# A change to a kernel

A Trainium2 kernel in Tile. Each change is traced through the code before it is run; then its result is given, and at the end why.

## The reference

~~~python
import jax, jax.numpy as jnp
from jax import lax
import numpy as np
D_MODEL = 1024
BATCH = 1
SEQ = 512
DEPTH = 2
N_MIXERS = 2
FOURIER_GROUPS = 4
FOURIER_GROUP_DIM = D_MODEL // FOURIER_GROUPS
RET_HEADS = 4
RET_QK_DIM = D_MODEL // RET_HEADS
RET_V_DIM = 2 * RET_QK_DIM
RET_CHUNK = 128
ROPE_BASE = 10000.0
D_FF = -(-8 * D_MODEL // (3 * 256)) * 256
EPS = 1e-6
kernel_name = "hybrid_fourier_retention_adaln_encoder"
def rmsnorm(x, g):
    xf = x.astype(jnp.float32)
    y = xf * lax.rsqrt(jnp.mean(xf * xf, axis=-1, keepdims=True) + EPS)
    return (y * g.astype(jnp.float32)).astype(x.dtype)
def modulate(h, shift, scale):
    return h * (1.0 + scale[:, None, :]) + shift[:, None, :]
def fourier_mixer(h, w_o):
    B, S, D = h.shape
    hg = h.astype(jnp.float32).reshape(B, S, FOURIER_GROUPS, FOURIER_GROUP_DIM)
    f = jnp.fft.fftn(hg, axes=(1, 3), norm="ortho").real.astype(h.dtype)
    return f.reshape(B, S, D) @ w_o
def rotary(x, pos):
    half = x.shape[-1] // 2
    inv_freq = ROPE_BASE ** (-jnp.arange(half, dtype=jnp.float32) / half)
    ang = pos[:, None] * inv_freq[None, :]
    cos, sin = jnp.cos(ang), jnp.sin(ang)
    x1, x2 = x[..., :half], x[..., half:]
    return jnp.concatenate([x1 * cos - x2 * sin, x1 * sin + x2 * cos], axis=-1)
def chunk_retention(q, k, v, log_gamma, inclusive):
    B, H, S, dk = q.shape
    dv = v.shape[-1]
    C = RET_CHUNK
    N = S // C
    to_chunks = lambda a: jnp.moveaxis(a.reshape(B, H, N, C, a.shape[-1]), 2, 0)
    qc, kc, vc = to_chunks(q), to_chunks(k), to_chunks(v)
    t = jnp.arange(C)
    diff = t[:, None] - t[None, :]
    mask = (diff >= 0) if inclusive else (diff > 0)
    lg = log_gamma.astype(jnp.float32)[:, None, None]
    dmask = jnp.where(mask, jnp.exp(jnp.where(mask, diff, 0).astype(jnp.float32) * lg), 0.0)
    tf = t.astype(jnp.float32)[None, :, None]
    q_decay = jnp.exp((tf + 1.0) * lg)
    k_decay = jnp.exp((C - 1.0 - tf) * lg)
    chunk_decay = jnp.exp(C * lg)
    def step(R, xs):
        qb, kb, vb = xs
        scores = jnp.einsum('bhtd,bhsd->bhts', qb, kb) * dmask
        inner = jnp.einsum('bhts,bhsv->bhtv', scores, vb)
        cross = jnp.einsum('bhtd,bhdv->bhtv', qb, R) * q_decay
        R = R * chunk_decay + jnp.einsum('bhsd,bhsv->bhdv', kb * k_decay, vb)
        return R, inner + cross
    R0 = jnp.zeros((B, H, dk, dv), jnp.float32)
    _, out = lax.scan(step, R0, (qc, kc, vc))
    return jnp.moveaxis(out, 0, 2).reshape(B, H, S, dv)
def retention_mixer(h, w_in, w_out, log_g_fwd, log_g_bwd):
    B, S, _ = h.shape
    H, dk, dv = RET_HEADS, RET_QK_DIM, RET_V_DIM
    proj = h @ w_in
    q, k, v, g = jnp.split(proj, [H * dk, 2 * H * dk, 2 * H * dk + H * dv], axis=-1)
    heads = lambda a, d: a.astype(jnp.float32).reshape(B, S, H, d).transpose(0, 2, 1, 3)
    pos = jnp.arange(S, dtype=jnp.float32)
    q = rotary(heads(q, dk), pos)
    k = rotary(heads(k, dk), pos) * (dk ** -0.5)
    v = heads(v, dv)
    y_fwd = chunk_retention(q, k, v, log_g_fwd, True)
    flip = lambda a: jnp.flip(a, axis=2)
    y_bwd = flip(chunk_retention(flip(q), flip(k), flip(v), log_g_bwd, False))
    y = y_fwd + y_bwd
    mu = jnp.mean(y, axis=-1, keepdims=True)
    var = jnp.mean(jnp.square(y - mu), axis=-1, keepdims=True)
    y = (y - mu) * lax.rsqrt(var + EPS)
    y = y.transpose(0, 2, 1, 3).reshape(B, S, H * dv).astype(h.dtype)
    return (jax.nn.silu(g) * y) @ w_out
def swiglu(h, w_in, w_out):
    gate, up = jnp.split(h @ w_in, 2, axis=-1)
    return (jax.nn.silu(gate) * up) @ w_out
def setup_inputs(seed: int = 0) -> dict:
    key = jax.random.key(seed)
    ks = jax.random.split(key, 14)
    D, F = D_MODEL, D_FF
    n_four = len(range(0, DEPTH, N_MIXERS))
    n_ret = len(range(1, DEPTH, N_MIXERS))
    ret_in_w = 2 * RET_HEADS * RET_QK_DIM + 2 * RET_HEADS * RET_V_DIM
    ret_v_w = RET_HEADS * RET_V_DIM
    nrm = lambda k, shape, s: jax.random.normal(k, shape, jnp.float32) * s
    return {
        "x": nrm(ks[0], (BATCH, SEQ, D), 1.0),
        "c": nrm(ks[1], (BATCH, D), 1.0),
        "w_ada": nrm(ks[2], (DEPTH, D, 6 * D), 0.5 * D ** -0.5),
        "b_ada": nrm(ks[3], (DEPTH, 6 * D), 0.01),
        "norm_mix_g": 1.0 + nrm(ks[4], (DEPTH, D), 0.02),
        "norm_ffn_g": 1.0 + nrm(ks[5], (DEPTH, D), 0.02),
        "w_fourier_out": nrm(ks[6], (n_four, D, D), D ** -0.5),
        "w_ret_in": nrm(ks[7], (n_ret, D, ret_in_w), D ** -0.5),
        "w_ret_out": nrm(ks[8], (n_ret, ret_v_w, D), ret_v_w ** -0.5),
        "w_ffn_in": nrm(ks[9], (DEPTH, D, 2 * F), D ** -0.5),
        "w_ffn_out": nrm(ks[10], (DEPTH, F, D), F ** -0.5),
        "final_norm_g": 1.0 + nrm(ks[11], (D,), 0.02),
        "w_ada_final": nrm(ks[12], (D, 2 * D), 0.5 * D ** -0.5),
        "b_ada_final": nrm(ks[13], (2 * D,), 0.01),
    }
def reference(x, c, w_ada, b_ada, norm_mix_g, norm_ffn_g, w_fourier_out, w_ret_in, w_ret_out,
              w_ffn_in, w_ffn_out, final_norm_g, w_ada_final, b_ada_final):
    hidx = jnp.arange(RET_HEADS, dtype=jnp.float32)
    log_g_fwd = jnp.log1p(-jnp.exp2(-5.0 - hidx))
    log_g_bwd = jnp.flip(log_g_fwd)
    c_act = jax.nn.silu(c)
    for i in range(DEPTH):
        mod = c_act @ w_ada[i] + b_ada[i]
        sh1, sc1, g1, sh2, sc2, g2 = jnp.split(mod, 6, axis=-1)
        h = modulate(rmsnorm(x, norm_mix_g[i]), sh1, sc1)
        j = i // N_MIXERS
        if i % N_MIXERS == 0:
            m = fourier_mixer(h, w_fourier_out[j])
        else:
            m = retention_mixer(h, w_ret_in[j], w_ret_out[j], log_g_fwd, log_g_bwd)
        x = x + g1[:, None, :] * m
        h = modulate(rmsnorm(x, norm_ffn_g[i]), sh2, sc2)
        x = x + g2[:, None, :] * swiglu(h, w_ffn_in[i], w_ffn_out[i])
    shf, scf = jnp.split(c_act @ w_ada_final + b_ada_final, 2, axis=-1)
    return modulate(rmsnorm(x, final_norm_g), shf, scf)
_drawn_inputs = setup_inputs
def setup_inputs(seed=0):
    import zlib
    import numpy as np
    out = dict(_drawn_inputs(seed))
    spreads = {}
    factors = {'b_ada': 3.445,
     'norm_mix_g': 6.683,
     'norm_ffn_g': 6.915,
     'final_norm_g': 2.977,
     'b_ada_final': 4.284}
    for name, (base, spread) in spreads.items():
        noise = np.random.default_rng([zlib.crc32(name.encode()), seed]).standard_normal(out[name].shape)
        drawn = base * np.exp(spread * noise) if base else spread * noise
        out[name] = __import__('jax').numpy.asarray(drawn.astype(out[name].dtype))
    for name, factor in factors.items():
        out[name] = (out[name] * factor).astype(out[name].dtype)
    return out
~~~

## The kernel

This version passes the check below. Parts that the changes do not touch are left out, as marked.

~~~python
import math
from contextlib import ExitStack
import numpy as np
import concourse.bass as bass
import concourse.tile as tile
from concourse import mybir
from concourse._compat import with_exitstack
from concourse.masks import make_identity
F32 = mybir.dt.float32
F32R = mybir.dt.float32r
I32 = mybir.dt.int32
AF = mybir.ActivationFunctionType
ALU = mybir.AluOpType
P = 128
D = 1024
S = 512
DEPTH = 2
H = 4
DK = 256
DV = 512
FF = 2816
EPS = 1e-6
NT = S // P
ND = D // P
UNITS = FF // 256
FFN_SUPER = [(0, 3), (3, 2), (5, 2), (7, 2), (9, 2)]
FFN_AFTER = {3: [0], 5: [1], 7: [2], 10: [3, 4]}
# ... lines 28 to 35 stand in the diff
        plan[name] = (w, layer, k0, nk, c0, nc)
    for n in range(2):
        for kp in range(4):
            put(("wo", n, kp), "w_fourier_out", 0, 2 * kp, 2, 512 * n, 512)
    for i in range(DEPTH):
# ... lines 41 to 46 left out
        for ch in range(6):
            for q in range(ND):
                put(("ada", i, ch, q), "w_ada", i, None, None, 1024 * ch + P * q, P)
    for ch in range(2):
# ... lines 51 to 62 left out
def _packed(inputs):
    parts, where = {}, {}
    for name, (w, layer, k0, nk, c0, nc) in _plan().items():
        src = inputs[w] if layer is None else inputs[w][layer]
# ... lines 67 to 74 left out
def _tables():
# ... lines 76 to 81 left out
    scale = 1.0 / math.sqrt(S * g)
    ch = np.concatenate([np.cos(ang) * scale, np.sin(ang) * scale], axis=1)
    half = DK // 2
# ... lines 85 to 87 left out
    rot = np.concatenate([np.cos(a), np.sin(a)], axis=1)
# ... lines 89 to 104 left out
def trunk(ctx, tc, A, where, out):
    nc = tc.nc
    pool = lambda name, bufs, **kw: ctx.enter_context(tc.tile_pool(name=name, bufs=bufs, **kw))
    const = pool("const", 1)
# ... lines 109 to 116 left out
    small = pool("small", 2)
    psum = pool("psum", 8, space=bass.MemoryType.PSUM)
    RS = -8192.0
    def ps():
        return psum.tile([P, 512], F32, name="ps")
    def t2k():
        return tmp.tile([P, 512], F32, name="t2k")
    def t4k(dtype=F32):
        return big.tile([P, D], dtype, name="t4k")
    def held(tag, dtype=F32R):
        return hpool.tile([P, D], dtype, name=tag)
    def tok(m):
        return slice(m * P, (m + 1) * P)
    def half(n):
        return slice(n * 512, (n + 1) * 512)
    def f32(ap):
        return ap.bitcast(F32)
    def k2(t):
        return t.rearrange("p (k c) -> p k c", k=2)
    def k4(t):
        return t.rearrange("p (k c) -> p k c", k=4)
    def split(dst_h, dst_l, src, low=None):
        nc.scalar.copy(out=dst_h, in_=src)
        (low or nc.vector).tensor_tensor(out=dst_l, in0=src, in1=f32(dst_h), op=ALU.subtract)
    def mm3(o, a, b, first, last, **kw):
        (ah, al), (bh, bl) = a, b
# ... lines 143 to 175 stand in the diff
    nc.scalar.activation(out=warm, in_=warm, func=AF.Silu)
    make_identity(nc, ident)
    program = []
    def add(fn, *needs):
        program.append((needs, fn))
    steps, at, fresh = [], {}, []
    state = {"step": 0, "load": 0, "piece": 0}
    loads, ready, mods, low_on, opening, wide = {}, {}, {}, {}, set(), set()
    def pieces_of(step):
        if step[0] == "ada" or len(step) != 5:
            return [step]
        kind, i, u, tag, _ = step
        if (kind, i, u) in opening:
# ... lines 189 to 203 left out
    def high_low(raw, on=None):
        h = highs.tile([P, D], F32R, name="high")
        low = lows.tile([P, D], F32R, name="low")
        split(h, low, raw, on)
        return h, low
    def use_next():
# ... lines 210 to 220 left out
        else:
            h, low = (k2(t) for t in high_low(loads.pop(step), on=low_on.get(step)))
            ready[step] = [(h[:, k, :], low[:, k, :]) for k in range(2)]
    def combined(step):
        kind, i, u, tag, _ = step
        r = lambda k, s: loads[kind, i, u, k, s]
        def minus(dst, p, q, eng=nc.gpsimd):
# ... lines 228 to 239 left out
        elif tag == "6":
            t2 = comb.tile([P, D], F32, name="t2")
# ... lines 242 to 249 left out
    def settle(key):
        last = at["ada", *key, ND - 1]
        while state["step"] <= last:
            use_next()
    def run():
        for needs, fn in program:
            if needs:
                upto = max(at[n] for n in needs) + 1 + LOOK
                while state["step"] < min(upto, len(steps)):
                    use_next()
            fn(*[ready.pop(n) for n in needs])
    def conditioning(step, t):
        _, i, ch, q = step
        n = i * 6 + ch
        if q == 0:
            mods[i, ch] = const.tile([P, ND], F32, name=f"mod{n}")
        v = mods[i, ch]
        nc.vector.scalar_tensor_tensor(
            out=t, in0=t, scalar=1.0, in1=c_act, op0=ALU.mult, op1=ALU.mult, accum_out=v[:, q : q + 1]
        )
# ... lines 270 to 473 stand in the diff
                for k in range(2):
# ... lines 475 to 480 stand in the diff
                for i in range(2):
                    g, s = (j + i) // 2, hs + i * P
                    for k in range(2):
                        nc.tensor.matmul(
                            o[:, i * hs : (i + 1) * hs], ch[:, k, s : s + P], a[g][:, k, hs:S], start=k == 0, stop=k == 1
                        )
                nc.scalar.copy(out=sq[j // 4][:, j % 4 : j % 4 + 2, :], in_=o.rearrange("p (j t) -> p j t", t=hs))
            for t in sq:
                nc.gpsimd.memset(t[:, :, 0:1], 0.0)
            settle((0, 0))
            for g in range(4):
                nc.vector.scalar_tensor_tensor(
                    out=a[g][:, :, 0], in0=mods[0, 0][:, 2 * g : 2 * g + 2], scalar=float(S), in1=a[g][:, :, 0],
                    op0=ALU.mult, op1=ALU.add,
                )
            whole = None
            for j in range(ND):
# ... lines 498 to 502 left out
                if j < 4:
                    parts = k2(held(f"a{j + 10}"))
                    t = t2k()
                else:
                    if j % 2 == 0:
                        whole = k2(held(f"a{j // 2 + 2}", F32))
                    t = whole[:, j % 2, :]
                nc.vector.tensor_tensor(out=t[:, 0:hs], in0=pc[:, 0:hs], in1=q, op=ALU.subtract)
                nc.vector.tensor_tensor(
                    out=t[:, hs + 1 : S], in0=pc[:, hs - 1 : 0 : -1], in1=q[:, hs - 1 : 0 : -1], op=ALU.add
                )
                nc.scalar.copy(out=t[:, hs : hs + 1], in_=pc[:, hs : hs + 1])
                if j < 4:
                    split(parts[:, 0, :], parts[:, 1, :], t)
                    f.append((parts[:, 0, :], parts[:, 1, :]))
                else:
                    f.append((t,))
        add(front)
        names = [[("wo", n, kp) for kp in range(4)] for n in range(2)]
# ... lines 522 to 530 stand in the diff
        def p(self, tag):
            add(lambda w: self.product(tag, w), (*self.key, tag, 0))
        def ps(self, tags):
            for tag in tags:
                self.p(tag)
        def product(self, tag, w):
            norm = made["norm"]
            if tag in "127":
                self.__dict__["xwz"["127".index(tag)]] = ps()
            o = {"1": "x", "2": "w", "6": "x", "7": "z", "5": "x", "3": "x", "4": "z"}[tag]
            o = self.__dict__[o]
            for j in range(2):
                for k in range(4):
                    a = [t[:, k, tok(j) if self.turned else slice(0, 256)] for t in norm.op(tag)]
# ... lines 545 to 551 left out
            plus = {"2": "c11", "5": "c22", "4": "c21"}
            with tc.high_priority(offset=URGENT):
                if tag in copies:
                    t = t2k()
                    nc.scalar.copy(out=t, in_=o)
                    self.__dict__[copies[tag]] = t
                if tag in plus:
                    t = self.__dict__[plus[tag]]
                    nc.vector.tensor_tensor(out=t, in0=t, in1=self.z if tag == "5" else o, op=ALU.add)
            if tag in "2534":
                t, c, done = {"2": (0, 0, "c11"), "5": (1, 1, "c22"), "3": (0, 1, "x"), "4": (1, 0, "c21")}[tag]
# ... lines 563 to 582 stand in the diff
        c = {}
        def quarter(t, s, a, in_psum):
            if s == 0:
                nc.scalar.activation(out=a, in_=a, func=AF.Silu)
# ... lines 587 to 590 left out
            if t == 0:
                c["hid"] = k2(t4k(F32R)), k2(t4k(F32R))
            h, low = c["hid"]
            sl = slice(t * 256, (t + 1) * 256)
            nc.vector.tensor_tensor(out=sg, in0=up, in1=sg, op=ALU.mult)
            split(h[:, :, sl], low[:, :, sl], k2(sg))
            if t == 1:
                hid.extend((h[:, j, :], low[:, j, :]) for j in range(2))
        return quarter
    def ffn(i, following):
        hid, tail = [], []
        units = [Unit("fi", i, u, swiglu(hid)) for u in range(UNITS)]
        def drain():
            if tail:
                tail.pop(0)()
        def out_of(s):
# ... lines 607 to 618 stand in the diff
            if n == 2:
                u.p("7")
                drain()
# ... lines 622 to 624 left out
            elif n > 2:
# ... lines 626 to 629 left out
                u.ps("675")
            tail.extend([lambda u=u: u.p("3"), lambda u=u: u.p("4")])
            for s in FFN_AFTER.get(n, []):
                out_of(s)
    def retention(i, following):
        r, tail, banks = {}, [], {}
        turns = lambda h, *ms: add(lambda: [turn(m, h) for m in ms])
# ... lines 637 to 648 stand in the diff
            nc.sync.dma_start(out=r["mask"][:, 0:MASK_W], in_=A["t_mask"][:, h * MASK_W : (h + 1) * MASK_W])
        def rotary():
            new = {}
            def quarter(t, s, a, in_psum):
                if s not in new:
                    new[s] = r["qk"[s]] = k2(t4k(F32R)), k2(t4k(F32R))
                hi, lo = new[s]
                sl = slice(t * 256, (t + 1) * 256)
                u, v = t2k(), t2k()
                nc.vector.tensor_tensor(out=k2(u), in0=k2(a), in1=r["rot"][:, :, sl], op=ALU.mult)
                nc.vector.tensor_tensor(out=k2(v), in0=k2(a), in1=r["rot"][:, ::-1, sl], op=ALU.mult)
                nc.vector.tensor_tensor(out=u[:, 0:256], in0=u[:, 0:256], in1=u[:, 256:512], op=ALU.subtract)
                nc.vector.tensor_tensor(out=u[:, 256:512], in0=v[:, 0:256], in1=v[:, 256:512], op=ALU.add)
                split(hi[:, :, sl], lo[:, :, sl], k2(u))
            return quarter
        def values_in():
            new = {}
            def quarter(t, s, a, in_psum):
# ... lines 667 to 669 left out
                sl = slice(s * 256, (s + 1) * 256)
# ... lines 671 to 684 left out
        def scores(st):
            sc = ps()
# ... lines 687 to 695 left out
        def values():
            y = [ps() for _ in range(NT)]
            for st in range(NT):
                p = r.pop(("p", st))
                vh, vl = r["v", st // 2]
                for m in range(NT):
                    mm3(
                        y[m], (p[:, 0, tok(m)], p[:, 1, tok(m)]), (vh[:, st % 2, :], vl[:, st % 2, :]), st == 0, st == NT - 1
                    )
                if st + 2 < NT:
                    scores(st + 2)
            r["yn"] = [k2(spot(3 + n)) for n in range(2)]
            for m in range(NT):
                st6 = small.tile([P, 6], F32, name="st6")
                mv = small.tile([P, 2], F32, name="mv")
                sc = small.tile([P, 1], F32, name="gn_scale")
# ... lines 712 to 718 stand in the diff
                    out=r["yn"][m // 2][:, m % 2, :], in_=y[m], func=AF.Identity, scale=sc, bias=sh
                )
            if "early" in r:
                times(*r.pop("early"))
        def turn(m, h):
            o = ps()
            for k in range(4):
                nc.tensor.transpose(o[:, tok(k)], r["yn"][m // 2][:, m % 2, tok(k)], ident)
            if h < H - 1:
                if m == 0:
                    r["z", h] = scratch.tile([P, 4, S], F32, name=f"z{h}")
                t = t2k()
                nc.scalar.copy(out=t, in_=o)
                nc.sync.dma_start(out=r["z", h][:, :, tok(m)], in_=k4(t))
                return
            if m == 0:
                r["z"] = [(k2(t4k(F32R)), k2(t4k(F32R))) for _ in range(2)]
            for k in range(2):
                zh, zl = r["z"][k]
                split(zh[:, :, tok(m)], zl[:, :, tok(m)], k2(o[:, k * 256 : (k + 1) * 256]))
        def load_z(h, tags):
            parts = [k2(held(t) if tags else t4k(F32R)) for t in tags or range(4)]
            r["zz", h] = [parts[0:2], parts[2:4]]
            for k in range(4):
                t = t2k()
                nc.sync.dma_start(out=t, in_=r["z", h][:, k, :])
                zh, zl = r["zz", h][k // 2]
                split(zh[:, k % 2, :], zl[:, k % 2, :], t)
# ... lines 747 to 769 stand in the diff
                v = unit("v", h)
                v.p("1")
                drain()
                v.p("2")
                drain()
                add(lambda h=h: load_mask(h))
                v.ps("675")
                later(v)
            else:
                add(lambda: load_mask(0))
            add(lambda: scores(0))
            drain()
            add(lambda: scores(1))
            drain()
            add(values)
# ... lines 785 to 791 stand in the diff
                qk.p("1")
                drain()
                qk.p("2")
# ... lines 795 to 801 left out
        add(lambda: load_z(0, None))
        g.ps("12")
        add(lambda: load_z(1, ["a0", "a7", "a1", "a8"]))
        g.ps("67")
        add(lambda: load_z(2, ["a2", "a9", "a4", "a11"]))
# ... lines 807 to 810 left out
        g.p("4")
        out_piece(1, 0, 0)
        turns(H - 1, 0, 1)
# ... lines 814 to 831 stand in the diff
        start = len(program)
        fn(*args)
        return [n for needs, _ in program[start:] for n in needs]
    def mix(blocks, extra, skip, every):
        order = list(blocks[:skip])
        for n, b in enumerate(blocks[skip:]):
            if extra and n % every == 0:
                order.append(extra.pop(0))
            order.append(b)
        assert not extra
        return order
# ... lines 843 to 856 stand in the diff
def kernel(**inputs):
    import concourse.bacc as bacc
    from concourse.bass_utils import run_bass_kernel_spmd
    inputs = {k: np.asarray(v) for k, v in inputs.items()}
    arrays, where = _packed(inputs)
    f32 = np.float32
    def cols(v):
        return np.ascontiguousarray(v.reshape(ND, P).T)
# ... lines 865 to 877 stand in the diff
    for name, a in arrays.items():
# ... lines 879 to 886 stand in the diff
~~~

## The check

Each version is built for the chip and then run in the instruction-level simulator with its race detector on. The run must end, and the outputs must be finite and agree with the reference within bounds. A version can fail by a data race, a semaphore race, a deadlock, NaN or inf, wrong values, a read of memory that it has not written, or a refusal by the build. The simulator fills memory that was never written with NaN and refuses most reads of bytes that still belong to an earlier tile. Tile gives a tile its slot at its first write; tiles of one tag take their slots in the order in which the code first writes them, while other ready work may be reordered; a deadlock over slots is found when the kernel is built. The race detector takes semaphore waits and drains, with what follows from them, as order. Queue order serves between TensorE's matmuls and transposes, except in the row-tile case below; on another engine it does not order a compute instruction's write after an earlier compute instruction's read, whatever the distance. It also counts as data races, when nothing orders them, two engines on one PSUM bank and 32-partition quadrant, reads included; two matmuls from different row tiles of one tiling mode into one bank and quadrant; and two Pool instructions in which different Q7 cores both read or both write the same 16 partitions, the cores being counted from each operand's start partition. A wait on an engine's compute instruction covers its earlier compute instructions. Most reads of SBUF or PSUM bytes last written under another tensor's name are refused, padding included.

## Change 1, to the kernel above

~~~diff
--- before.py
+++ after.py
@@ -28,8 +28,9 @@
 MASK_W = 896
 LOOK = 4
 LOADS = 4
+SUMS = 2
+SCALE = 4
 URGENT = 500
-TURNS = {(2, 1, 0): 0, (3, 0, 2): 1}
 def _plan():
     plan = {}
     def put(name, w, layer, k0, nk, c0, nc):
@@ -143,33 +144,39 @@
         nc.tensor.matmul(o, ah, bh, start=first, stop=False, **kw)
         nc.tensor.matmul(o, ah, bl, start=False, stop=False, **kw)
         nc.tensor.matmul(o, al, bh, start=False, stop=last, **kw)
-    def rsqrt_of(v, scale, plus=EPS):
-        y = small.tile([P, 1], F32, name="rs_y")
-        m = small.tile([P, 1], F32, name="rs_m")
-        u = small.tile([P, 1], F32, name="rs_u")
-        nc.vector.tensor_scalar(out=m, in0=v, scalar1=scale, scalar2=plus, op0=ALU.mult, op1=ALU.add)
-        nc.vector.tensor_scalar(
-            out=y.bitcast(I32), in0=m.bitcast(I32), scalar1=-0.5, scalar2=float(0x5F3759DF), op0=ALU.mult, op1=ALU.add
-        )
+    def rsqrt_of(columns):
+        ys = [small.tile([P, 1], F32, name=f"rs_y{n}") for n in range(len(columns))]
+        us = [small.tile([P, 1], F32, name=f"rs_u{n}") for n in range(len(columns))]
+        every = list(zip(columns, ys, us))
+        for m, y, u in every:
+            nc.vector.tensor_scalar(
+                out=y.bitcast(I32), in0=m.bitcast(I32), scalar1=-0.5, scalar2=float(0x5F3759DF),
+                op0=ALU.mult, op1=ALU.add,
+            )
         s = 1.0
         for _ in range(3):
-            nc.vector.scalar_tensor_tensor(out=u, in0=y, scalar=m, in1=y, op0=ALU.mult, op1=ALU.mult)
-            nc.vector.scalar_tensor_tensor(out=y, in0=u, scalar=-3.0 * s * s, in1=y, op0=ALU.add, op1=ALU.mult)
+            for m, y, u in every:
+                nc.vector.scalar_tensor_tensor(out=u, in0=y, scalar=m, in1=y, op0=ALU.mult, op1=ALU.mult)
+            for m, y, u in every:
+                nc.vector.scalar_tensor_tensor(
+                    out=y, in0=u, scalar=-3.0 * s * s, in1=y, op0=ALU.add, op1=ALU.mult
+                )
             s = -2.0 * s**3
         assert s == RS
-        return y
+        return ys
+    def guarded(v, scale):
+        m = small.tile([P, 1], F32, name="rs_m")
+        nc.vector.tensor_scalar(out=m, in0=v, scalar1=scale, scalar2=EPS, op0=ALU.mult, op1=ALU.add)
+        return m
     c_act = const.tile([P, D], F32, name="c_act")
-    gains = const.tile([P, 4 * ND], F32, name="gains")
+    gains = const.tile([P, 5 * ND], F32, name="gains")
     bias = const.tile([P, 14 * ND], F32, name="bias")
-    gfin = const.tile([P, ND], F32, name="gfin")
-    gate = {}
-    def new_gate():
-        gate["now"] = spot(4)
-        return gate["now"]
     scratch = pool("scratch", 1, space=bass.MemoryType.DRAM)
     def spot(n, dtype=F32):
         return xpool.tile([P, D], dtype, name=f"x{n}")
-    x = [spot(m) for m in range(NT)]
+    x = [spot(n) for n in range(4)]
+    def xt(j):
+        return x[j // 2][:, half(j % 2)]
     ident = const.tile([P, P], F32, name="ident")
     warm = small.tile([P, 1], F32, name="warm")
     nc.vector.memset(warm, 0.0)
@@ -270,204 +277,206 @@
         if q < ND - 1:
             return
         nc.vector.tensor_tensor(out=v, in0=v, in1=bias[:, n * ND : (n + 1) * ND], op=ALU.add)
-        if i == DEPTH and ch == 1:
-            nc.vector.scalar_tensor_tensor(out=v, in0=v, scalar=1.0, in1=gfin, op0=ALU.add, op1=ALU.mult)
-            nc.vector.tensor_scalar(out=v, in0=v, scalar1=1.0 / RS, scalar2=None, op0=ALU.mult)
-        elif i < DEPTH and ch in (1, 4):
+        if (i, ch) == (DEPTH, 1) or i < DEPTH and ch in (1, 4):
             g = 2 * i + (ch == 4)
             nc.vector.scalar_tensor_tensor(
                 out=v, in0=v, scalar=1.0, in1=gains[:, g * ND : (g + 1) * ND], op0=ALU.add, op1=ALU.mult
             )
-    def broadcast(key, r):
-        settle(key)
-        for n in range(2):
-            o = ps()
-            for j in range(4):
-                k = 4 * n + j
-                nc.tensor.transpose(o[:, tok(j)], mods[key][:, k : k + 1].broadcast_to([P, P]), ident)
-            nc.scalar.copy(out=r[:, half(n)], in_=o)
-    part_ss = {}
-    def square(m, n, t):
-        ss = small.tile([P, 1], F32, name=f"ss{n}")
-        nc.scalar.activation(out=t[:, half(n)], in_=x[m][:, half(n)], func=AF.Square, accum_out=ss)
-        return ss
-    def first_half(m):
-        t = t4k()
-        ss = square(m, 0, t)
-        nc.vector.tensor_scalar(out=ss, in0=ss, scalar1=1.0 / D, scalar2=EPS, op0=ALU.mult, op1=ALU.add)
-        part_ss[m] = t, ss
-    def normed(m):
-        if m not in part_ss:
-            first_half(m)
-        t, ss = part_ss.pop(m)
-        return t, rsqrt_of(square(m, 1, t), 1.0 / D, ss)
+    def part(t):
+        return slice(t * 256, (t + 1) * 256)
     class Norm:
         def __init__(self, i, sc, sh):
             self.key = (i, sc), (i, sh)
-            self.xn = {}
+            self.turned, self.mean = {}, {}
             self.start()
-        def stats(self, m):
-            t, r = normed(m)
-            nc.vector.tensor_scalar(out=t, in0=x[m], scalar1=r, scalar2=1.0 / RS, op0=ALU.mult, op1=ALU.mult)
-            self.xn[m] = t
-        def turn(self, m):
+        def sums(self, t, j):
+            for c in range(2):
+                if j in (0, 4, 7):
+                    self.turned[c] = ps()
+                o = self.turned[c]
+                nc.tensor.transpose(o[:, tok(j % 4)], xt(j)[:, part(t)][:, tok(c)], ident)
+                if j not in (3, 6, 7):
+                    continue
+                cols = slice(0 if j < 7 else 384, 512 if j != 6 else 384)
+                ss = small.tile([P, 1], F32, name=f"ss{c}{j}")
+                with tc.high_priority(offset=URGENT):
+                    nc.scalar.activation(out=o[:, cols], in_=o[:, cols], func=AF.Square, accum_out=ss)
+                    if j == 3:
+                        nc.vector.tensor_scalar(out=ss, in0=ss, scalar1=1.0 / D, scalar2=EPS, op0=ALU.mult, op1=ALU.add)
+                    else:
+                        nc.vector.scalar_tensor_tensor(
+                            out=ss, in0=ss, scalar=1.0 / D, in1=self.mean[t, c], op0=ALU.mult, op1=ALU.add
+                        )
+                self.mean[t, c] = ss
+        def scale(self, t):
             for k in self.key:
                 settle(k)
-            scale, shift = (mods[k] for k in self.key)
-            t = self.xn.pop(m)
+            o = ps()
+            with tc.high_priority(offset=URGENT):
+                for c, r in enumerate(rsqrt_of([self.mean[t, c] for c in range(2)])):
+                    nc.tensor.transpose(o[:, tok(c)], r.broadcast_to([P, P]), ident)
+                self.spread(t, o[:, 0:256])
+        def modulated(self, t, j, r, dst):
+            sc, sh = (mods[k][:, j : j + 1] for k in self.key)
+            nc.vector.scalar_tensor_tensor(out=dst, in0=xt(j)[:, part(t)], scalar=sc, in1=r, op0=ALU.mult, op1=ALU.mult)
+            nc.scalar.activation(out=dst, in_=dst, func=AF.Identity, bias=sh)
+        def spread(self, t, r):
             for k in range(2):
-                o = ps()
-                t2 = t[:, half(k)]
+                q = t4k()
                 for j in range(4):
-                    d = 4 * k + j
-                    nc.tensor.transpose(o[:, tok(j)], t[:, tok(d)], ident)
-                with tc.high_priority(offset=URGENT):
-                    for j in range(4):
-                        d = 4 * k + j
-                        sc, sh = scale[:, d : d + 1], shift[:, d : d + 1]
-                        if k == 0:
-                            nc.scalar.activation(out=t2[:, tok(j)], in_=o[:, tok(j)], func=AF.Identity, scale=sc, bias=sh)
-                        else:
-                            nc.vector.tensor_scalar(
-                                out=t2[:, tok(j)], in0=o[:, tok(j)], scalar1=sc, scalar2=sh, op0=ALU.mult, op1=ALU.add
-                            )
-                    self.placed(m, k, t2.rearrange("p (j t) -> p j t", t=P))
+                    self.modulated(t, 4 * k + j, r, q[:, part(j)])
+                self.placed(t, k, q)
     class Quarters(Norm):
         TAGS = {"1": 0, "2": 1, "6": 2, "3": 3, "7": 4, "5": 5, "4": 6}
         def start(self):
             self.h, self.l, self.q = {}, {}, {}
-        def placed(self, m, k, t):
-            c = tok(m % 2)
-            self.q[m, k] = t
+        def placed(self, t, k, q):
             def parts(tag, src):
-                if tag not in self.h:
-                    n = self.TAGS[tag]
-                    self.h[tag], self.l[tag] = k4(held(f"a{n}")), k4(held(f"a{n + 7}"))
-                split(self.h[tag][:, :, c], self.l[tag][:, :, c], src)
-            def combine(eng, dst, p, q, op):
-                eng.tensor_tensor(out=dst, in0=p, in1=q, op=op)
-            if m < 2:
-                parts("12"[k], t)
-            elif k == 1:
-                a11, a12, a21, a22 = (self.q.pop(n) for n in ((m - 2, 0), (m - 2, 1), (m, 0), (m, 1)))
-                s3 = t2k().rearrange("p (j t) -> p j t", t=P)
-                combine(nc.vector, s3, a11, a21, ALU.subtract)
-                parts("7", s3)
-                combine(nc.vector, a21, a21, a22, ALU.add)
-                combine(nc.vector, a11, a21, a11, ALU.subtract)
-                parts("6", a11)
+                n = self.TAGS[tag]
+                h, low = held(f"a{n}"), held(f"a{n + 7}")
+                split(h, low, src)
+                self.h[tag], self.l[tag] = k4(h), k4(low)
+            def combine(dst, p, q, op):
+                nc.vector.tensor_tensor(out=dst, in0=p, in1=q, op=op)
+            self.q[t, k] = q
+            if t == 0:
+                parts("12"[k], q)
+            elif k == 0:
+                a11 = self.q[0, 0]
+                combine(a11, a11, q, ALU.subtract)
+                parts("7", a11)
+            else:
+                s3, a12, a21 = (self.q.pop(n) for n in ((0, 0), (0, 1), (1, 0)))
+                combine(a21, a21, q, ALU.add)
+                parts("4", q)
+                combine(q, q, s3, ALU.subtract)
+                parts("6", q)
                 parts("5", a21)
-                combine(nc.vector, a12, a12, a11, ALU.subtract)
+                combine(a12, a12, q, ALU.subtract)
                 parts("3", a12)
-                parts("4", a22)
         def op(self, t):
             return self.h[t], self.l[t]
-    class Final:
-        def __init__(self):
-            self.shift, self.scale = held("a0", F32), held("a1", F32)
-            broadcast((DEPTH, 0), self.shift)
-            broadcast((DEPTH, 1), self.scale)
-        def stats(self, m):
-            t, r = normed(m)
-            for n, eng in ((1, nc.gpsimd), (0, nc.vector)):
-                c = half(n)
-                nc.vector.scalar_tensor_tensor(
-                    out=t[:, c], in0=x[m][:, c], scalar=r, in1=self.scale[:, c], op0=ALU.mult, op1=ALU.mult
-                )
-                eng.tensor_tensor(out=t[:, c], in0=t[:, c], in1=self.shift[:, c], op=ALU.add)
-                nc.sync.dma_start(out=out[tok(m), c], in_=t[:, c])
-        def turn(self, m):
+    class Final(Norm):
+        def start(self):
             pass
-    def add_gated(m, n, o):
-        c = half(n)
-        t = t2k()
-        nc.vector.tensor_tensor(out=t, in0=o, in1=gate["now"][:, c], op=ALU.mult)
-        nc.vector.tensor_tensor(out=x[m][:, c], in0=x[m][:, c], in1=t, op=ALU.add)
-    def out_product(a, names, tail):
+        def spread(self, t, r):
+            for j in range(0, ND, 2):
+                y = t2k()
+                for k in range(2):
+                    self.modulated(t, j + k, r, y[:, part(k)])
+                nc.sync.dma_start(out=out[j * P : (j + 2) * P, part(t)].rearrange("(k p) t -> p k t", p=P), in_=k2(y))
+    def add_gated(key, j, sl, o):
+        nc.vector.scalar_tensor_tensor(
+            out=xt(j)[:, sl], in0=o, scalar=mods[key][:, j : j + 1], in1=xt(j)[:, sl], op0=ALU.mult, op1=ALU.add
+        )
+    def out_product(a, names, key, tail):
         last = 2 * len(names[0]) - 1
         for n in range(2):
             banks = []
             for i, name in enumerate(names[n]):
                 def act(w, n=n, i=i, banks=banks):
                     if i == 0:
-                        banks += [ps() for _ in range(NT)]
-                    for m in range(NT):
+                        settle(key)
+                        banks += [ps() for _ in range(4)]
+                    for j in range(4):
                         for k, b in enumerate(w):
                             kt = 2 * i + k
-                            mm3(banks[m], [t[:, tok(m)] for t in a(kt)], b, kt == 0, kt == last)
+                            mm3(banks[j], [t[:, tok(j)] for t in b], a(kt), kt == 0, kt == last)
                         if 2 * i + 1 == last:
-                            add_gated(m, n, banks[m])
+                            add_gated(key, 4 * n + j, slice(0, S), banks[j])
                 add(act, name)
                 if tail:
                     tail.pop(0)()
-    def out_product_last(a, names, following, late=0, before=None, banks=None):
-        def act(*w):
-            w = w[: len(w) // 2], w[len(w) // 2 :]
-            w = [[b for piece in p for b in piece] for p in w]
-            nxt = following()
-            made["norm"] = nxt
-            waiting = []
-            def finish(m, n, o):
+    def out_product_last(a, names, key, following, late=0):
+        w, waiting, squared = {}, [], []
+        def act(t, n, *pieces):
+            if (t, n) == (0, 0):
+                made["norm"] = following()
+            nxt = made["norm"]
+            if t == 0:
+                w[n] = [b for piece in pieces for b in piece]
+            def finish(t, j, o):
                 with tc.high_priority(offset=URGENT):
-                    add_gated(m, n, o)
-                    if n == 0:
-                        first_half(m)
+                    add_gated(key, j, part(t), o)
+                squared.append((t, j))
+            for c in range(4):
+                j = 4 * n + c
+                o = ps()[:, 0:256]
+                for k, b in enumerate(w[n]):
+                    first, last = k == 0, k == len(w[n]) - 1
+                    b, m = [p[:, tok(c)] for p in b], [p[:, part(t)] for p in a(k)]
+                    if len(b) == 2:
+                        mm3(o, b, m, first, last)
                     else:
-                        nxt.stats(m)
-            for m in range(NT):
-                for n in range(2):
-                    o = banks[m, n] if banks else ps()
-                    for k, b in enumerate(w[n]):
-                        if (m, n, k) in TURNS:
-                            nxt.turn(TURNS[m, n, k])
-                        first, last = k == 0 and not banks, k == len(w[n]) - 1
-                        if len(b) == 2:
-                            mm3(o, [t[:, tok(m)] for t in a(k)], b, first, last)
-                        else:
-                            nc.tensor.matmul(o, a(k)[0][:, tok(m)], b[0], start=first, stop=last)
-                    waiting.append((m, n, o))
-                    if m >= late:
-                        if before and m == late and n == 0:
-                            before()
-                        while waiting:
-                            finish(*waiting.pop(0))
-        add(act, *names[0], *names[1])
+                        nc.tensor.matmul(o, b[0], m[0], start=first, stop=last)
+                waiting.append((t, j, o))
+                g = t * ND + j
+                if g >= late:
+                    settle(key)
+                    while waiting:
+                        finish(*waiting.pop(0))
+                for _ in range(2):
+                    if len(squared) > SUMS:
+                        nxt.sums(*squared.pop(0))
+                if g == ND - 1 + SCALE:
+                    nxt.scale(0)
+        for t in range(2):
+            for n in range(2):
+                add(lambda *p, t=t, n=n: act(t, n, *p), *(names[n] if t == 0 else ()))
+    def last_sums():
+        for j in range(ND - SUMS, ND):
+            made["norm"].sums(1, j)
     made = {}
     def fourier():
         hs = S // 2
         f = []
         def front():
             tab = []
+            xin = []
             for m in range(NT):
-                nc.sync.dma_start(out=x[m], in_=A["x"][tok(m), :])
+                t = t4k()
+                nc.sync.dma_start(out=t, in_=A["x"][tok(m), :])
+                xin.append(t)
                 t = t2k()
                 nc.sync.dma_start(out=t, in_=A["t_seq"][:, m * S : (m + 1) * S])
                 tab.append(t)
             nc.sync.dma_start(out=c_act, in_=A["c"].broadcast_to([P, D]))
             nc.sync.dma_start(out=gains, in_=A["gains"])
             nc.sync.dma_start(out=bias, in_=A["b"])
-            nc.sync.dma_start(out=gfin, in_=A["g_final"])
             cht = t4k()
             nc.sync.dma_start(out=cht, in_=A["t_ch"])
             ch = k2(cht)
             issue(LOADS)
-            banks = [ps() for _ in range(ND)]
+            banks = {}
+            def turn(m):
+                for k in range(2):
+                    o = ps()
+                    for j in range(4):
+                        nc.tensor.transpose(o[:, tok(j)], xin[m][:, tok(4 * k + j)], ident)
+                    for i in range(2):
+                        nc.scalar.copy(out=k2(x[2 * k + i])[:, :, tok(m)], in_=k2(o[:, part(i)]))
             for m in range(NT):
                 tabs = k2(held(f"a{m}"))
                 xh, xl = held(f"a{m + 4}"), held(f"a{m + 8}")
                 nc.gpsimd.tensor_scalar(out=tabs[:, 0, :], in0=tab[m], scalar1=1.0, scalar2=0.0, op0=ALU.mult, op1=ALU.add)
                 nc.gpsimd.tensor_tensor(out=tabs[:, 1, :], in0=tab[m], in1=f32(tabs[:, 0, :]), op=ALU.subtract)
-                _, r = normed(m)
-                nc.scalar.mul(out=xh, in_=x[m], mul=r)
+                ss = small.tile([P, 1], F32, name="ss")
+                nc.scalar.activation(out=xl, in_=xin[m], func=AF.Square, accum_out=ss)
+                (r,) = rsqrt_of([guarded(ss, 1.0 / D)])
+                nc.scalar.mul(out=xh, in_=xin[m], mul=r)
                 nc.vector.scalar_tensor_tensor(
-                    out=xl, in0=x[m], scalar=r, in1=f32(xh), op0=ALU.mult, op1=ALU.subtract
+                    out=xl, in0=xin[m], scalar=r, in1=f32(xh), op0=ALU.mult, op1=ALU.subtract
                 )
+                if m == 0:
+                    turn(0)
                 for d in range(ND):
+                    if m == 0:
+                        banks[d] = ps()
                     mm3(banks[d], (xh[:, tok(d)], xl[:, tok(d)]), (tabs[:, 0, :], tabs[:, 1, :]), m == 0, m == NT - 1)
             nc.scalar.activation(out=c_act, in_=c_act, func=AF.Silu)
+            nc.vector.tensor_scalar(out=gains, in0=gains, scalar1=1.0 / RS, scalar2=None, op0=ALU.mult)
             settle((0, 1))
-            scale = small.tile([P, ND], F32, name="scale")
-            nc.vector.tensor_scalar(out=scale, in0=mods[0, 1], scalar1=1.0 / RS, scalar2=None, op0=ALU.mult)
+            scale = mods[0, 1]
             a = []
             for g in range(4):
                 t = k2(held(f"a{g}", F32))
@@ -475,6 +484,8 @@
                     d = 2 * g + k
                     nc.scalar.mul(out=t[:, k, :], in_=banks[d], mul=scale[:, d : d + 1])
                 a.append(t)
+            for m in range(1, NT):
+                turn(m)
             sq = [k4(t4k()) for _ in range(2)]
             for j in range(0, ND, 2):
                 o = ps()
@@ -522,9 +533,7 @@
         for n in names:
             for name in n[:2]:
                 low_on[name] = nc.gpsimd
-        out_product_last(
-            lambda k: f[k], names, lambda: Quarters(0, 4, 3), late=1, before=lambda: broadcast((0, 2), new_gate())
-        )
+        out_product_last(lambda k: f[k], names, (0, 2), lambda: Quarters(0, 4, 3), late=6)
     class Unit:
         def __init__(self, kind, i, u, quarter, turned=False, urgent=0):
             self.key, self.quarter, self.turned, self.urgent = (kind, i, u), quarter, turned, urgent
@@ -563,20 +572,17 @@
                 with tc.high_priority(offset=self.urgent):
                     self.quarter(t, c, self.__dict__[done], tag == "3")
     def first_units(u0, u1, u2):
-        turn = lambda m: add(lambda: made["norm"].turn(m))
         for u in (u0, u1, u2):
             opening.add(u.key)
             for t in ("126" if u is u0 else "1" if u is u1 else "2"):
                 low_on[(*u.key, t, 0)] = nc.gpsimd
         wide.add(u1.key)
         u0.p("1")
+        add(last_sums)
         u0.p("2")
-        turn(2)
-        u1.p("1")
-        u1.p("2")
-        turn(3)
-        u2.p("1")
-        u2.p("2")
+        add(lambda: made["norm"].scale(1))
+        u1.ps("12")
+        u2.ps("12")
         for u, t in ((u0, "7"), (u0, "6"), (u1, "7"), (u0, "5"), (u1, "6"), (u0, "3"), (u0, "4"), (u1, "5")):
             u.p(t)
     def swiglu(hid):
@@ -607,12 +613,10 @@
             u0, nu = FFN_SUPER[s]
             names = [[("fo", i, u, n) for u in range(u0, u0 + nu)] for n in range(2)]
             a = lambda k: hid[2 * u0 + k]
-            if s == 0:
-                add(lambda: broadcast((i, 5), new_gate()))
             if s + 1 < len(FFN_SUPER):
-                out_product(a, names, tail)
+                out_product(a, names, (i, 5), tail)
             else:
-                out_product_last(a, names, following)
+                out_product_last(a, names, (i, 5), following)
         first_units(*units[:3])
         for n in range(1, UNITS):
             u = units[n]
@@ -637,12 +641,12 @@
         def drain():
             if tail:
                 tail.pop(0)()
-        def keep_x(ms):
-            for m in ms:
-                r["x", m] = scratch.tile([P, D], F32, name=f"keep{m}")
-                nc.sync.dma_start(out=r["x", m], in_=x[m])
-        def load_rot():
-            r["rot"] = k2(spot(0))
+        def keep_x():
+            for n in range(4):
+                r["x", n] = scratch.tile([P, D], F32, name=f"keep{n}")
+                nc.sync.dma_start(out=r["x", n], in_=x[n])
+        def load_rot(n):
+            r["rot"] = k2(spot(n))
             nc.sync.dma_start(out=r["rot"], in_=A["t_rot"].rearrange("p (k t) -> p k t", t=S))
         def load_mask(h):
             r["mask"] = spot(0)
@@ -712,7 +716,7 @@
                 sh = small.tile([P, 1], F32, name="gn_shift")
                 nc.vector.bn_stats(out=st6, in_=y[m])
                 nc.vector.bn_aggr(out=mv, in_=st6)
-                rs = rsqrt_of(mv[:, 1:2], 1.0)
+                (rs,) = rsqrt_of([guarded(mv[:, 1:2], 1.0)])
                 nc.vector.tensor_scalar(out=sc, in0=rs, scalar1=1.0 / RS, scalar2=None, op0=ALU.mult)
                 nc.vector.scalar_tensor_tensor(out=sh, in0=mv[:, 0:1], scalar=-1.0, in1=sc, op0=ALU.mult, op1=ALU.mult)
                 nc.scalar.activation(
@@ -747,23 +751,29 @@
         def out_piece(h, kp, n):
             def act(w):
                 if h == kp == 0:
-                    for m in range(NT):
-                        banks[m, n] = ps()
+                    settle((i, 2))
+                    banks[n] = [ps() for _ in range(4)]
                 zh, zl = r["zz", h][kp]
-                for m in range(NT):
+                end = (h, kp) == (H - 2, 1)
+                for j in range(4):
                     for k, b in enumerate(w):
-                        mm3(banks[m, n], (zh[:, k, tok(m)], zl[:, k, tok(m)]), b, h == kp == k == 0, False)
+                        mm3(
+                            banks[n][j], [t[:, tok(j)] for t in b], (zh[:, k, :], zl[:, k, :]), h == kp == k == 0,
+                            end and k == 1,
+                        )
+                    if end:
+                        add_gated((i, 2), 4 * n + j, slice(0, S), banks[n][j])
             add(act, ("ro", h, n, kp))
         def unit(kind, h):
             quarter, turned = {"qk": (rotary, False), "v": (values_in, True), "g": (gated, True)}[kind]
             return Unit(kind, 0, h, quarter(), turned, URGENT)
         def later(u):
             tail.extend([lambda: u.p("3"), lambda: u.p("4")])
-        add(lambda: (keep_x([0]), load_rot()))
+        add(lambda: load_rot(4))
         v = unit("v", 0)
         g = unit("g", 0)
         first_units(unit("qk", 0), v, g)
-        add(lambda: keep_x(range(1, NT)))
+        add(keep_x)
         later(v)
         for h in range(H):
             if h:
@@ -785,7 +795,7 @@
             if h:
                 g = unit("g", h)
             if h + 1 < H:
-                add(load_rot)
+                add(lambda: load_rot(0))
                 g.ps("12675" if h else "765")
                 later(g)
                 qk = unit("qk", h + 1)
@@ -814,18 +824,14 @@
         out_piece(1, 1, 0)
         turns(H - 1, 2, 3)
         def back():
-            for m in range(NT):
-                x[m] = spot(m)
-                nc.sync.dma_start(out=x[m], in_=r["x", m])
-            broadcast((i, 2), new_gate())
-        for h, kp, n in [(0, 0, 1), (0, 1, 1), (1, 0, 1), (1, 1, 1), (2, 0, 0), (2, 1, 0), (2, 0, 1), (2, 1, 1)]:
-            if (h, kp, n) == (0, 0, 1):
-                add(back)
+            for n in range(4):
+                x[n] = spot(n)
+                nc.sync.dma_start(out=x[n], in_=r["x", n])
+        add(back)
+        for h, kp, n in [(2, 0, 0), (2, 1, 0)] + [(h, kp, 1) for h in range(H - 1) for kp in range(2)]:
             out_piece(h, kp, n)
         names = [[("ro", H - 1, n, kp) for kp in range(2)] for n in range(2)]
-        out_product_last(
-            lambda k: [t[:, k % 2, :] for t in r["z"][k // 2]], names, following, banks=banks
-        )
+        out_product_last(lambda k: [t[:, k % 2, :] for t in r["z"][k // 2]], names, (i, 2), following)
     def chunk(i, ch):
         return [("ada", i, ch, q) for q in range(ND)]
     def phase(fn, *args):
@@ -843,14 +849,15 @@
     wo = phase(fourier)
     f0 = phase(ffn, 0, lambda: Quarters(1, 1, 0))
     re = phase(retention, 1, lambda: Quarters(1, 4, 3))
-    f1 = phase(ffn, 1, Final)
+    f1 = phase(ffn, 1, lambda: Final(DEPTH, 1, 0))
     cut = next(n for n, name in enumerate(re) if name[0] == "ro")
     re1, re2 = re[:cut], re[cut:]
-    wo.sort(key=lambda n: n[2] // 2)
     steps += chunk(0, 1) + chunk(0, 0) + wo + chunk(0, 2) + chunk(0, 4) + chunk(0, 3)
     steps += mix(f0, chunk(0, 5) + chunk(1, 1) + chunk(1, 0) + chunk(1, 2) + chunk(1, 4), 8, 2)
     steps += re1 + mix(re2, chunk(1, 3) + chunk(1, 5), 2, 1)
     steps += mix(f1, chunk(DEPTH, 0) + chunk(DEPTH, 1), 8, 2)
+    add(last_sums)
+    add(lambda: made["norm"].scale(1))
     at.update({n: i for i, n in enumerate(steps)})
     fresh += [p for s in steps for p in pieces_of(s)]
     run()
@@ -865,13 +872,14 @@
     arrays["x"] = np.ascontiguousarray(inputs["x"][0])
     arrays["c"] = inputs["c"].reshape(1, D)
     arrays["gains"] = np.concatenate(
-        [cols(inputs[n][i]) for i in range(DEPTH) for n in ("norm_mix_g", "norm_ffn_g")], axis=1
+        [cols(inputs[n][i]) for i in range(DEPTH) for n in ("norm_mix_g", "norm_ffn_g")]
+        + [cols(inputs["final_norm_g"])],
+        axis=1,
     )
     arrays["b"] = np.concatenate(
         [cols(b) for b in inputs["b_ada"].reshape(-1, D)] + [cols(b) for b in inputs["b_ada_final"].reshape(-1, D)],
         axis=1,
     )
-    arrays["g_final"] = cols(inputs["final_norm_g"])
     arrays.update(_tables())
     nc = bacc.Bacc("TRN2", target_bir_lowering=False, num_devices=1)
     A, feeds = {}, {}
@@ -879,8 +887,8 @@
         a = np.ascontiguousarray(a)
         feeds[f"in_{name}"] = a
         A[name] = nc.dram_tensor(f"in_{name}", a.shape, mybir.dt.from_np(a.dtype), kind="ExternalInput").ap()
-    out = nc.dram_tensor("out_y", (S, D), F32, kind="ExternalOutput").ap()
+    out = nc.dram_tensor("out_y", (D, S), F32, kind="ExternalOutput").ap()
     with tile.TileContext(nc) as tc:
         trunk(tc, A, where, out)
     r = run_bass_kernel_spmd(nc, [feeds], core_ids=[0])
-    return np.asarray(r.results[0]["out_y"]).reshape(1, S, D)
+    return np.ascontiguousarray(np.asarray(r.results[0]["out_y"]).T).reshape(1, S, D)
~~~

### Trace

1. The hunks in order.
   - Constants: `SUMS`, `SCALE` added, `TURNS` removed.
   - `rsqrt_of` takes ready columns and returns a list (tags `rs_y0/1`, `rs_u0/1`); `guarded` makes `rs_m`. `gains` grows to 5*ND; `gfin`, `gate` go.
   - `x` becomes feature-major: `xt(j)` is half of `x[j // 2]`, [128, 512 tokens].
   - `conditioning`: the final gain is folded in like the others.
   - `Norm` gets `sums`, `scale`, `modulated`, `spread`; `Quarters.placed`, `Final`, `add_gated`, `out_product` and `out_product_last` are rewritten.
   - `fourier.front`: tokens land in `xin` (t4k) and are transposed into `x`.
   - `first_units`: `last_sums` and `scale(1)` replace the turns.
   - Retention: `keep_x`, `load_rot(4)`, `out_piece`, `back`, last product.
   - Step order, the gains array, and an output of shape (D, S) transposed on the host.

2. Front: does `turn` place features correctly? For k=1, `o` holds features 4..7. `x[2 * k + i]` with i=1 is x[3], which is `xt(6)`, `xt(7)`; `part(1)` of `o` is j=2,3, features 6 and 7. Correct. The output `k2(x)[:, :, tok(m)]` and the input are both [128,2,128]. `turn(0)` plus `for m in range(1, NT): turn(m)` write all 512 columns before any `add_gated`.

3. PSUM in the front. `turn(0)` takes two banks, then `banks[d] = ps()` takes eight at m=0. The last two of these wait only for the scalar copies out of `turn(0)`, which need nothing later. `turn(1)` to `turn(3)` follow the eight `nc.scalar.mul` evacuations. No cycle. In t4k, four `xin` and `cht` are live; `sq` is first written after the last `turn`. The retention holds four `zz` tiles of head 0 and four `z` tiles together both before and after the change, so at least eight slots exist.

4. Is `xl` as the target of Square a hazard? It is fully rewritten by the later `scalar_tensor_tensor`, and Tile orders writers. `accum_out=ss` is F32, so the sum is not low precision.

5. Scaling by RS. `gains` is multiplied by 1/RS after its DMA and before `settle((0, 1))`. `front` has no needs, so `run` calls no `use_next` earlier, and no conditioning sees unscaled gains. For (DEPTH, 1) g=4, columns 32..39, the fifth block `cols(final_norm_g)`. `scale = mods[0, 1]` therefore already carries 1/RS against r = RS·rsqrt. Closed.

6. `sums` by hand.
   - j=0 takes two banks, and j=0..3 fill columns 0..511. At j=3 Square covers 0:512 and adds EPS.
   - j=4 takes two banks, and j=4..6 fill 0:384. At j=6 `cols` is 0:384.
   - j=7 takes two fresh banks, writes `tok(3)`, and reads 384:512.
   
   No unwritten PSUM column is read, and EPS enters once. ScalarE writes fp32 to PSUM, which the Trainium skill's PSUM page allows. `ss{c}{j}` tags with two buffers hold t=0 and t=1.

7. When is `scale(0)` reached? g=11. With `late=0`, ten entries have been popped by then, (0,0) to (1,1). With `late=6`, g=6 puts in 7 and pops 2; the popped total is 4, 6 and 8 at g=7, 8 and 9, so (0,7) is done. Afterwards (1,6) and (1,7) remain, exactly those of `last_sums` (`range(6, 8)`).

8. Banks in `out_product_last`. With `late=6`, seven outputs are live at g=6. `finish` is then traced for all of them before `sums` asks for two more, which wait on those reads. `settle(key)` there drives ada steps, whose vector work takes no PSUM. The n=1 `wo` pieces have already been popped, because g=6 lies in act (0,1). At t=1 no needs are passed and `w[n]` keeps the pieces. The old single act held all eight as well, and also settled inside itself.

9. Could dropping `wo.sort` break slots? The steps now run n=0 then n=1, matching the acts' needs. The pool sizes are in left-out lines. The live set at the end is the same eight pieces, with four steps looked ahead.

10. Matmul shapes. Stationary `p[:, tok(c)]` is [128,128] of a weight piece; moving `a(k)` is [128,256] or [128,512] tokens. The output is features 4n+c by tokens, matching `add_gated(key, j, ...)`. `f`, `hid` and `z` all end in 512 tokens. For `f[4..7]` single tensors meet single weights through the `len(b) == 2` test, as before.

11. `scale` and `modulated`. The `rsqrt_of` list is finished before the loop of transposes. r of [P,1] broadcast to [P,P] and transposed puts each token's factor on every partition. `modulated` has one PSUM input (`r`), x from SBUF and a pointer scalar: legal for VectorE. `add_gated` likewise has only `o` in PSUM.

12. The algebra in `placed`. `a11 - a21` gives S3, tag 7. Then a21+a22 = S1, tag 5; a22 − S3 = a21+a22−a11 = S2, tag 6; a12 − S2, tag 3. Tag 4 splits `q` before it is overwritten, and Tile orders that. All equal the old terms. At `scale(0)` only a0, a7, a1, a8 are written; `f` holds a10..a13, a4 and a5, so there is no overlap. In retention, `zz` of head 1 in those tags was last read by `out_piece(1, 1, 1)`, earlier in the code.

13. Are operands ready in `first_units`? `u0` tags 1 and 2 need only `t==0` and `t==1` columns as k4 tiles [P,4,256] of tags "1" and "2", written at `scale(0)`. Tag 7 comes after `scale(1)`. Banks at `scale(1)`: u0's x and w plus `o`; the pair of `sums` banks beside them also stays under eight.

14. Retention's spots. The new norm still reads x in `scale(1)`, so rot must not sit in spot(0) then. `load_rot(4)` uses x4, which has no other user since `gate` went, until `yn` takes `spot(3 + n)` in `values`. All seven products of qk 0 lie in `first_units`, so rot is finished by then. `keep_x` follows `first_units` and precedes `load_mask(0)` into spot(0). Could hidden `values_in` lines write x1..x3 earlier? The old code kept x1..x3 only after `first_units` too, and it passes the check.

15. `out_piece`. Banks n=0 start at (0,0,0) and close at (2,1,0), after `back` reloads x; banks n=1 begin afterwards. `stop` falls on the last matmul at `end and k == 1`. The last head starts its own groups and adds onto x, and gating is linear. Bank pressure is four instead of the old eight.
    The printed lines show (1,0,0) and (1,1,0); (0,*,0) must be in left-out lines, and the old code needed those too.

16. Output. `y` [P,2,256] goes to rows j·128..(j+2)·128 by `(k p) t -> p k t`. The partition stays dim 0 on the SBUF side. t=0 and t=1 write different columns, and the host transposes back. The final `last_sums` and `scale(1)` are added before `run()`.

17. Space: a few [P,1] tags more in `small`, while the x tags stay at five; growth is small.

18. No fault was found. The riskiest access is the residual read in `scale(1)` during retention's opening. It closes on `load_rot(4)` and on `add(keep_x)` standing after `first_units`. Remaining doubt lies in hidden pool sizes and hidden users of the removed names. The forecast is a pass.

Verdict before the run: it passes the check (chance of passing: 80 in 100).

### Result

The version passed the check.

## Why change 1 passed

A near version produced NaN or inf:

~~~text
output 0 (1, 512, 1024): relative error nan (under 2e-2 is asked for); farthest at (0, 256, 0): nan for 0.5864837765693665; 262144 of 524288 elements are not finite
~~~

From that version to this one (the hunks that bear on the fault; 7 others are left out):

~~~diff
--- before.py
+++ after.py
@@ -847,4 +857,6 @@
     steps += re1 + mix(re2, chunk(1, 3) + chunk(1, 5), 2, 1)
     steps += mix(f1, chunk(DEPTH, 0) + chunk(DEPTH, 1), 8, 2)
+    add(last_sums)
+    add(lambda: made["norm"].scale(1))
     at.update({n: i for i, n in enumerate(steps)})
     fresh += [p for s in steps for p in pieces_of(s)]
~~~

The near version breaks at the end of the program. `out_product_last` calls `scale(0)` when `g == ND - 1 + SCALE`, which is g = 11, and `SUMS` keeps (1, 6) and (1, 7) back. So token half 1 is never scaled inside it. Quarters norms get `last_sums` and `scale(1)` from `first_units`. `Final` has no unit after it, so only the two lines after the last `mix`, `add(last_sums)` and `add(lambda: made["norm"].scale(1))`, finish it. They run `Final.spread`, whose `dma_start` writes `out[..., part(1)]`.

The near version lacks these two lines. Its message gives 262144 of 524288 elements, which is 256 tokens × 1024 features, and names token 256, feature 0: this fits the half that `spread(1, ...)` stores. Unwritten memory is NaN by the stated check. A bad statistic in a norm up to the retention's is an unlikely rival: retention mixes tokens, so NaN there would likely not have left exactly one half of the output NaN. The second FFN's norm comes after that mixing, so this argument does not reach it; the missing stores give the count by themselves.

The deciding rule comes from the code and the check: every output column needs a store. The 7 hunks left out are not printed, and they are not needed to explain the message.

On a chip. No chip run of this version is shown, and a pass in the simulator leaves that open.

The trace in hindsight. The forecast was right. Step 16 decided it: it traced the stores for t=0 and t=1 and named the final `last_sums` and `scale(1)` before `run()`. Step 7 recounts correctly: ten entries popped at g = 11, and (1, 6) and (1, 7) remaining afterwards, at the end.

Step 13 is false in "need only `t==0` and `t==1` columns": tags 1 and 2 come from `parts("12"[k], q)` under `if t == 0`, so only token half 0, with k 0 and 1.

Step 9 rested on left-out pool sizes. Step 14 on left-out `values_in` lines, and step 15 on left-out `out_piece` calls. The pass settles those for this build. Step 18 ranked the retention residual read highest, while the near version failed at the program's tail.

To carry over. When a change moves part of a stage's work into the stage that follows, check that the last stage, which has no follower, still runs that part, and count the output columns its stores cover.
